# A change to a kernel

A Trainium2 kernel in Tile for eight cores. Each change is traced through the code before it is run; then its result is given, and at the end why.

## The inputs

From the reference program:

~~~python
D_MODEL = 2048
BATCH = 1
SEQ = 256
DEPTH = 1
HEAD_DIM = 128
MOBA_HEADS = 8
MOBA_BLOCK = 256
MOBA_TOPK = 3
MOBA_Q_CHUNK = 32
SB_HEADS = 8
SB_Q_BLOCK = 128
POOL_WINDOWS = (2, 4, 8, 16)
POOL_GROUPS = len(POOL_WINDOWS)
POOL_GROUP = 256
POOL_WIDTH = POOL_GROUP * POOL_GROUPS
MOBA_WIDTH = MOBA_HEADS * HEAD_DIM
SB_WIDTH = SB_HEADS * HEAD_DIM
N_BRANCH = 3
IN_WIDTH = 3 * MOBA_WIDTH + POOL_WIDTH + 3 * SB_WIDTH + N_BRANCH * D_MODEL
D_FF = -(-8 * D_MODEL // (3 * 256)) * 256
REL_BUCKETS = 32
REL_MAX_EXACT = 16
REL_MAX_DIST = 2048
EPS = 1e-6
NEG = -1e30
kernel_name = "hybrid_moba_pool_stickbreak_block"
_drawn_inputs = setup_float32
def setup_float32(seed: int = 0) -> dict:
    key = jax.random.key(0)
    ks = jax.random.split(key, 16)
    nrm = lambda k, shape, fan: jax.random.normal(k, shape, jnp.float32) * (fan ** -0.5)
    return {
        "x": jax.random.normal(ks[0], (BATCH, SEQ, D_MODEL), jnp.float32),
        "norm_mix": 1.0 + 0.02 * jax.random.normal(ks[1], (DEPTH, D_MODEL), jnp.float32),
        "norm_ffn": 1.0 + 0.02 * jax.random.normal(ks[2], (DEPTH, D_MODEL), jnp.float32),
        "w_in": nrm(ks[3], (DEPTH, D_MODEL, IN_WIDTH), D_MODEL),
        "w_pool": nrm(ks[4], (DEPTH, POOL_GROUPS, POOL_GROUP, POOL_GROUP), POOL_GROUP),
        "pool_scale": 1.0 + 0.02 * jax.random.normal(ks[5], (DEPTH, POOL_WIDTH), jnp.float32),
        "w_br_a": nrm(ks[6], (DEPTH, MOBA_WIDTH, D_MODEL), MOBA_WIDTH),
        "w_br_b": nrm(ks[7], (DEPTH, POOL_WIDTH, D_MODEL), POOL_WIDTH),
        "w_br_c": nrm(ks[8], (DEPTH, SB_WIDTH, D_MODEL), SB_WIDTH),
        "w_out": nrm(ks[9], (DEPTH, D_MODEL, D_MODEL), D_MODEL),
        "w_gate": nrm(ks[10], (DEPTH, D_MODEL, D_FF), D_MODEL),
        "w_up": nrm(ks[11], (DEPTH, D_MODEL, D_FF), D_MODEL),
        "w_down": nrm(ks[12], (DEPTH, D_FF, D_MODEL), D_FF),
        "rel_bias": 0.5 * jax.random.normal(ks[13], (MOBA_HEADS, REL_BUCKETS), jnp.float32),
        "norm_final": 1.0 + 0.02 * jax.random.normal(ks[14], (D_MODEL,), jnp.float32),
    }
def setup_float32(seed=0):
    import zlib
    import numpy as np
    out = dict(_drawn_inputs(seed))
    spreads = {}
    factors = {'norm_mix': 4.138, 'norm_ffn': 12.543, 'pool_scale': 6.064, 'norm_final': 7.749}
    for name, (base, spread) in spreads.items():
        noise = np.random.default_rng([zlib.crc32(name.encode()), seed]).standard_normal(out[name].shape)
        drawn = base * np.exp(spread * noise) if base else spread * noise
        out[name] = __import__('jax').numpy.asarray(drawn.astype(out[name].dtype))
    for name, factor in factors.items():
        out[name] = (out[name] * factor).astype(out[name].dtype)
    return out
def setup_inputs():
    return {k: jnp.asarray(v).astype(jnp.bfloat16) for k, v in setup_float32(0).items()}
~~~

## The kernel

This version passes the check below. Lines that stand in the diff are not repeated here, as marked.

~~~python
import math
import ml_dtypes
import numpy as np
import concourse.bass as bass
import concourse.tile as tile
from concourse import mybir
BF = mybir.dt.bfloat16
F32 = mybir.dt.float32
AF = mybir.ActivationFunctionType
ALU = mybir.AluOpType
AX = mybir.AxisListType
ET = mybir.EngineType
A8 = ("core_a", "core_b", "hbm")
GROUPS = [list(range(8))]
D = 2048
EPS = 1e-6
NEG = -1e30
SCALE = 128 ** -0.5
def input_shard_spec():
    col = (None, None, A8)
    return {
        "w_br_a": col,
        "w_br_b": col,
        "w_br_c": col,
        "w_out": col,
        "w_gate": col,
        "w_up": col,
# ... lines 28 to 35 stand in the diff
    n = np.maximum(d, 0)
    nf = np.maximum(n, 1).astype(np.float32)
    large = 16 + (np.log(nf / np.float32(16)) / np.float32(math.log(2048 / 16)) * 16).astype(np.int32)
    return np.where(n < 16, n, np.minimum(large, 31))
def _tables():
    dist = np.arange(384) - 127
    bias = np.zeros((34, 384), np.float32)
    ok = dist >= 0
# ... lines 44 to 56 stand in the diff
        flags[c, :, 1] = 1.0 - fm
        flags[c, :, 2] = -fm
# ... lines 59 to 74 stand in the diff
        P = es.enter_context(tc.sbuf_pool(name="per", bufs=1))
        OV = es.enter_context(tc.sbuf_pool(name="ovl", bufs=1))
        T = es.enter_context(tc.sbuf_pool(name="tmp", bufs=2))
        ACC = es.enter_context(tc.psum_pool(name="acc", bufs=6))
        TP = es.enter_context(tc.psum_pool(name="tps", bufs=2))
        DR = es.enter_context(tc.tile_pool(name="drm", bufs=1, space=bass.MemoryType.DRAM))
        def acc(name):
            return ACC.tile([128, 512], F32, tag="acc", name=name)
        def tps(name, dt=F32):
            return TP.tile([128, 512 if dt == F32 else 1024], dt, tag="tp", name=name)
        yg = [P.tile([128, 8, 256], BF, name=f"yg{j}") for j in range(3)]
        mg = [[P.tile([128, 8, 128], BF, name=f"mg{t}{c}") for c in range(2)] for t in range(2)]
# ... lines 87 to 100 stand in the diff
        biasE = P.tile([34, 384], BF, name="biasE")
        relr = P.tile([32, 2], BF, name="relr")
        cc = es.enter_context(tc.collective(replica_groups=GROUPS, shared_outs=shared, sems=n_sem))
        es.enter_context(tc.manual_schedule(engines={ET.PE, ET.Activation, ET.DVE, ET.SP, ET.Pool}))
        sem_at = [0]
        def send(dst, src, pattern, acquire):
            s = cc.sems[sem_at[0]]
            sem_at[0] += 1
            inc = cc.remote_dma_broadcast_einops(dst, src, remote_sem=s, repeat=pattern)
            cc.wait_inc(s, inc, acquire=[acquire])
        AG = "R p f -> S p R f"
        stream = []
        def load(dst, src, ahead=2.6):
            i = nc.sync.dma_start(out=dst, in_=src)
            queued = 0.0
            for j in range(len(stream) - 1, -1, -1):
                if queued >= ahead or len(stream) - j > 7:
                    tc.add_manual_dep(
                        i.ins, stream[j][0].ins.name,
                        mybir.DependencyInfo(mybir.DependencyClass.Sync, mybir.DependencyReason.DATA),
                        reason="weights stream",
                    )
                    break
                queued += stream[j][1]
            stream.append((i, math.prod(dst.shape) * 2 / 330e3))
            return i
        xt = OV.tile([128, 2, D], BF, name="xt", offset=57344)
        wqkv = OV.tile([128, 16, 3, 256], BF, name="wqkv", offset=0)
        wgt = OV.tile([128, 16, 3, 256], BF, name="wgt", offset=24576)
        wu = OV.tile([128, 16, 256], BF, name="wu", offset=49152)
        wdn = OV.tile([128, 8, 5, 256], BF, name="wdn", offset=0)
# ... lines 132 to 141 stand in the diff
        qkv_base = (pid // 4) * 4096 + (pid % 4) * 256
        w_qkv_v = w_in[:, bass.ds(qkv_base, 3072)].rearrange("(j p) (b c) -> p j b c", p=128, c=1024)[:, :, :, 0:256]
        w_u_v = w_in[:, bass.ds(3072 + (pid // 2) * 256, 256)].rearrange("(j p) c -> p j c", p=128)
        w_g_v = w_in[:, 7168:13312].rearrange("(j p) (b c) -> p j b c", p=128, c=2048)[:, :, :, bass.ds(pid * 256, 256)]
        nc.scalar.dma_start(out=xt[:, :, 0:256], in_=x_v[:, :, 0:256])
        nc.scalar.dma_start(out=idb[:], in_=c_idb[:, :])
        nc.scalar.dma_start(out=g16[:], in_=ins["norm_mix"][0].rearrange("(j p) -> j p", p=128))
# ... lines 149 to 155 stand in the diff
        nc.scalar.dma_start(out=relr[:], in_=ins["rel_bias"].rearrange("h b -> b h"), allow_slow_non_contiguous=True)
        nc.scalar.dma_start(out=biasE[:], in_=c_bias[:, :])
        for i in range(1, 4):
            load(xt[:, :, 512 * i : 512 * i + 512], x_v[:, :, 512 * i : 512 * i + 512], 4.5)
            for k in range(4 * i, 4 * i + 4):
                load(wqkv[:, k], w_qkv_v[:, k], 4.5)
# ... lines 162 to 172 stand in the diff
                load(wgt[:, 4 * i : 4 * i + 4, b], w_g_v[:, 4 * i : 4 * i + 4, b])
        gff = P.tile([128, 2], BF, name="gff")
        load(gff[:], ins["norm_ffn"][0].rearrange("(c p) -> p c", p=128), 4.5)
# ... lines 176 to 183 stand in the diff
        wg_v = ins["w_gate"][0].rearrange("(j p) c -> p j c", p=128)
        wup_v = ins["w_up"][0].rearrange("(j p) c -> p j c", p=128)
        def after(i, producer):
            tc.add_manual_dep(
                i.ins, producer.ins.name,
                mybir.DependencyInfo(mybir.DependencyClass.Sync, mybir.DependencyReason.DATA),
                reason="exchange before weights",
            )
        zer = P.tile([128, 512], BF, name="zer")
        nc.vector.memset(zer[:], 0.0)
        warm = acc("warm")
        for _ in range(5):
            nc.tensor.matmul(warm[:], zer[:, 0:128], zer[:], start=True, stop=True)
        onesf = P.tile([128, 128], F32, name="onesf")
        nc.vector.memset(onesf[:], 1.0)
        epst = P.tile([128, 1], F32, name="epst")
        nc.vector.memset(epst[:], EPS)
        seg = P.tile([128, 384], BF, name="seg")
        nc.vector.memset(seg[:], 1.0)
        nc.vector.memset(seg[:, 128:129], 0.0)
        idf = P.tile([128, 128], F32, name="idf")
        gT = P.tile([128, 16], F32, name="gT")
        gp = tps("gp", BF)
        nc.tensor.transpose(gp[:, 0:16], g16[:], idb[0:16, 0:16])
        nc.vector.tensor_copy(gT[:], gp[:, 0:16])
        nc.vector.tensor_copy(idf[:], idb[:])
        def rstd_of(ssum, n, name):
            r = P.tile([128, n], F32, name=name)
            nc.scalar.activation(r[:], ssum, AF.Ln, bias=epst[:], scale=1.0 / D)
            nc.scalar.activation(r[:], r[:], AF.Exp, scale=-0.5)
            return r
        def across(r, name):
            p = tps(name + "p")
            for t in range(2):
# ... lines 218 to 228 stand in the diff
            nc.tensor.matmul(o, l, r, start=first, stop=last, skip_group_check=True)
        ssx = P.tile([128, 2, 4], F32, name="ssx")
        q_ps, k_ps, v_ps = acc("q"), acc("k"), acc("v")
        def turn(j):
            tp = tps("xtp", BF)
            for kk in range(2):
                k = 2 * j + kk
                for t in range(2):
# ... lines 237 to 243 stand in the diff
                junk = T.tile([128, 512], BF, tag="jk", name=f"jk{t}")
                nc.scalar.activation(junk[:], xs, AF.Square, accum_out=ssx[:, t, i : i + 1])
        def qkv(j):
            for kk in range(2):
                k = 2 * j + kk
# ... lines 249 to 261 stand in the diff
            bvp = tps("bvp")
# ... lines 263 to 273 stand in the diff
        for j in range(8):
            if j == 0:
                qkv(j)
                turn(1)
            else:
                if j < 7:
                    turn(j + 1)
# ... lines 281 to 292 stand in the diff
        nc.vector.tensor_tensor(qT[:], v2(q_ps[:]), two(rB), ALU.mult)
        nc.vector.tensor_tensor(kT[:, :, ::-1], v2(k_ps[:]), two(rB), ALU.mult)
        for t in range(2):
            nc.scalar.activation(vs[:, t, :], v_ps[:, t * 256 : t * 256 + 256], AF.Copy, scale=rstd[:, t : t + 1])
# ... lines 297 to 321 stand in the diff
        s_ps, ab = [None, None], [None, None]
        def scores(h):
            s_ps[h] = s = acc("s")
            mm(s[:, 0:128], qT[:, h, 0:128], kT[:, h, 128:256], True, True)
            mm(s[:, 128:384], qT[:, h, 128:256], kT[:, h, :], False, True)
        def soft(h):
            zm = T.tile([128, 384], F32, name="zm")
            nc.vector.scalar_tensor_tensor(zm[:], s_ps[h][:, 0:384], SCALE, msk[:, h, :], ALU.mult, ALU.add)
            yield
            na = T.tile([128, 384], F32, name="na")
            nc.scalar.activation(na[:], zm[:], AF.Abs)
            yield
            nc.scalar.activation(na[:], na[:], AF.Exp, scale=-1.0)
            yield
            nc.scalar.activation(na[:], na[:], AF.Ln, bias=1.0)
            yield
            mx = T.tile([128, 2], F32, name="mx")
            for i, p in enumerate(parts):
                nc.vector.tensor_reduce(mx[:, i : i + 1], zm[:, p], AX.X, ALU.max)
                yield
            nb = T.tile([128, 2], F32, name="nb")
            nc.vector.tensor_scalar(nb[:], mx[:], nfm, None, ALU.mult)
            yield
            nc.vector.scalar_tensor_tensor(na[:], zm[:], 0.0, na[:], ALU.max, ALU.add)
            yield
            cum = T.tile([128, 384], F32, name="cum")
            nc.vector.tensor_tensor_scan(cum[:], seg[:], na[:], 0.0, ALU.mult, ALU.add)
            yield
            nc.vector.scalar_tensor_tensor(zm[:], cum[:], nfs, zm[:], ALU.mult, ALU.add)
            yield
            ssum = T.tile([128, 2], F32, name="ssum")
            for i, p in enumerate(parts):
                nc.scalar.activation(zm[:, p], zm[:, p], AF.Exp, bias=nb[:, i : i + 1], accum_out=ssum[:, i : i + 1])
                yield
            rs = T.tile([128, 2], F32, name="rs")
            nc.vector.tensor_scalar(rs[:], ssum[:], fm, fs, ALU.mult, ALU.add)
            yield
            nc.vector.reciprocal(rs[:], rs[:])
            yield
            ab[h] = T.tile([128, 384], BF, name="ab")
            for i, p in enumerate(parts):
                nc.vector.tensor_scalar(ab[h][:, p][:, ::-1], zm[:, p], rs[:, i : i + 1], None, ALU.mult)
                yield
        def mix_t(h):
            tp = tps("atp", BF)
            for i in range(3):
                nc.tensor.transpose(tp[:, i * 128 : i * 128 + 128], ab[h][:, i * 128 : i * 128 + 128], idb[:])
            aT = T.tile([128, 384], BF, name="aT")
            nc.vector.tensor_copy(aT[:], tp[:, 0:384])
            return aT
        def mix_y(h, aT):
            y = acc("y")
            mm(y[:, 0:256], vs[:, 0, h * 128 : h * 128 + 128], aT[:, 0:256], True, False)
            mm(y[:, 128:256], vs[:, 1, h * 128 : h * 128 + 128], aT[:, 256:384], False, True)
            nc.vector.tensor_copy(ysend[h][:], y[:, 0:256])
            send(yg[h][:], ysend[h][:], AG, yg[h][:])
        sg = P.tile([128, 3, 2, 256], BF, name="sg")
        gz = OV.tile([128, 3, 2, 256], F32, name="gz", offset=57344)
        g_ps = {}
        def gates(b, c, ks=range(16)):
# ... lines 382 to 388 stand in the diff
        scores(0)
        scores(1)
        both = [soft(0), soft(1)]
        for _ in range(3):
            next(both[0])
        pool_in(range(8, 16))
        for n in range(100):
# ... lines 396 to 406 stand in the diff
        aT0 = mix_t(0)
        pool_y()
        gates(0, 1, range(0, 8))
        mix_y(0, aT0)
        aT1 = mix_t(1)
        gates(0, 1, range(8, 16))
        mix_y(1, aT1)
        gates_out(0)
        nc.scalar.preload_act_table_set("sigmoid_and_others")
        for b in (1, 0):
            nc.scalar.activation(sg[:, b], gz[:, b], AF.Sigmoid)
        gates(2, 0)
        gates(2, 1)
        gates_out(2)
        nc.scalar.activation(sg[:, 2], gz[:, 2], AF.Sigmoid)
        nc.scalar.preload_act_table_set("natural_log_exp_and_others")
        gffF = P.tile([128, 2], F32, name="gffF")
# ... lines 424 to 430 stand in the diff
        cut = halves
        rest = [(k, b, v) for k in range(4) for b, v in ((0, wg_v), (1, wup_v))]
        def load_rest(n, producer):
            for _ in range(n):
                k, b, v = rest.pop(0)
                s = slice(4 * k, 4 * k + 4)
                ld = load(wgu1[:, s, b], v[:, s, 0:256])
                if producer is not None:
                    after(ld, producer)
        load_rest(3, None)
# ... lines 441 to 447 stand in the diff
            ts = halves[t]
            for c in range(2):
                b_ps = {b: acc("br") for b in (0, 2)}
                for b, rs_ in ((0, range(0, 8, 2)), (2, range(0, 8, 2)), (0, range(1, 8, 2)), (2, range(1, 8, 2))):
                    for r in rs_:
                        w = wbr[0] if b == 0 else wbr[1]
                        mm(b_ps[b][:, 0:128], w[:, r, cut[c]], yg[r % 2][:, (b // 2) * 4 + r // 2, ts], r == 0, r == 7)
                tb = {b: T.tile([128, 128], F32, tag=f"tb{b}", name=f"tb{b}") for b in (0, 2)}
                nc.vector.tensor_tensor(tb[0][:], b_ps[0][:, 0:128], sg[:, 0, c, ts], ALU.mult)
                nc.vector.tensor_tensor(tb[0][:], tb[0][:], tbp[:, c, ts], ALU.add)
                nc.vector.tensor_tensor(tb[2][:], b_ps[2][:, 0:128], sg[:, 2, c, ts], ALU.mult)
                done = nc.vector.tensor_tensor(ms[t][c][:], tb[0][:], tb[2][:], ALU.add)
                send(mg[t][c][:], ms[t][c][:], AG, mg[t][c][:])
                if t == 0:
                    load_rest(1, done)
        for t in range(2):
            h_ps = [acc("h") for c in range(2)]
# ... lines 465 to 470 stand in the diff
                    mm(o, wout[:, k, cut[c]], mg[t][k % 2][:, k // 2, :], False, k == 15)
# ... lines 472 to 478 stand in the diff
        load_rest(len(rest), done)
        for i in range(4):
            s = slice(4 * i, 4 * i + 4)
            for b, v in ((0, wg_v), (1, wup_v)):
                ld = load(wgu2[:, s, b], v[:, s, 256:704])
        gfb = P.tile([128, 256], BF, name="gfb")
        load(gfb[:], ins["norm_final"][:].partition_broadcast(128))
        wd_v = ins["w_down"][0].rearrange("(r f) n -> r f n", f=704)
        wd5 = wd_v[:, 0:640, :].rearrange("r (i p) n -> p r i n", p=128)
        for i in range(3):
            load(wdn[:, :, i], wd5[:, :, i])
        gu_ps = {}
        def ffn_mm(tiles, hv, ks):
            for k in ks:
                for i in tiles:
                    w, off = (wgu1, i * 128) if i < 2 else (wgu2, (i - 2) * 128)
                    first = i not in gu_ps
                    if first:
                        gu_ps[i] = acc("gu")
                    for b in range(2):
                        if hv is None:
                            o = v2(gu_ps[i][:, b * 256 : b * 256 + 256])
                            m = hg[:, k // 2, :, cut[k % 2]]
                        else:
                            o = gu_ps[i][:, b * 256 + hv * 128 : b * 256 + hv * 128 + 128]
                            m = hg[:, k // 2, hv, cut[k % 2]]
                        mm(o, w[:, k, b, off : off + 128], m, first and b == 0, k == 15)
# ... lines 506 to 516 stand in the diff
            if i >= 3:
                after(load(wdn[:, :, i], wd5[:, :, i]), done)
        order = range(16)
        ffn_mm((0, 1), 0, order[:8])
        sp_ = tps("ssp")
        for t in range(2):
            for c in range(2):
                mm(sp_[:, t : t + 1], sqs[t][:, c, :], onesf[:, 0:1], t == 0 and c == 0, c == 1)
        nc.vector.tensor_copy(sss[:], sp_[:, 0:2])
        send(ssg[:], sss[:], AG, ssg[:])
        ffn_mm((0, 1), 0, order[8:])
        ffn_mm((0, 1), 1, range(16))
        st2 = P.tile([128, 2], F32, name="st2")
        nc.vector.tensor_reduce(st2[:], ssg[:].rearrange("p r t -> p t r"), AX.X, ALU.add)
        r2 = rstd_of(st2[:], 2, "r2")
        nc.scalar.preload_act_table_set("silu_and_others")
        rB2 = across(r2, "rB2")
        ffn_out(0)
        ffn_out(1)
        ffn_mm((2, 3), None, range(16))
        ffn_out(2)
        nc.gpsimd.tensor_copy(wgh[:], wgu2[:, :, :, 384:448])
        ffn_out(3)
        ffn_mm((4,), None, range(16))
        ffn_out(4)
        ps = acc("gu")
        for k in range(16):
            nc.tensor.matmul(
                v2(ps[:, 0:256]), wgh[:, k].rearrange("p b c -> p (b c)"),
# ... lines 546 to 574 stand in the diff
            nc.vector.tensor_tensor(fsd[:, 0 : n // 2].bitcast(BF), d_ps[:, 0:n], gfb[:, cs], ALU.mult)
            junk = T.tile([128, 256], F32, tag="f1k", name="fjk")
# ... lines 577 to 586 stand in the diff
        for hlf in range(2):
            rsl = slice(hlf * 4, hlf * 4 + 4)
            nc.vector.tensor_scalar(obs[0][:, rsl, :], finA[:, rsl, 0:128].bitcast(BF), rfA[:], None, ALU.mult)
# ... lines 590 to 596 stand in the diff
        nc.vector.tensor_tensor(sfB[:, 1:2], sfB[:, 0:1], sfB[:, 1:2], ALU.add)
        rfB = rstd_of(sfB[:, 1:2], 1, "rfB")
        for q, eng in ((0, nc.sync), (2, nc.scalar), (1, nc.sync), (3, nc.sync)):
            rsl = slice(2 * q, 2 * q + 2)
            for c in range(2):
                o, i_ = obs[1][:, rsl, endc[c]], finB[c][:, rsl, 0 : (endc[c].stop - endc[c].start) // 2].bitcast(BF)
                if q == 2:
                    nc.scalar.activation(o, i_, AF.Copy, scale=rfB[:])
                else:
                    nc.vector.tensor_scalar(o, i_, rfB[:], None, ALU.mult)
            eng.dma_start(out=out[128:256, q * 512 : q * 512 + 512], in_=obs[1][:, rsl, :].rearrange("p r c -> p (r c)"))
~~~

## The check

Each version is built for the chip and then run in the instruction-level simulator with its race detector on. The run must end, and the outputs must be finite and agree with the reference within bounds. A version can fail by a data race, a semaphore race, a deadlock, NaN or inf, wrong values, a read of memory that it has not written, or a refusal by the build. The simulator fills memory that was never written with NaN and refuses most reads of bytes that still belong to an earlier tile. Tile gives a tile its slot at its first write; tiles of one tag take their slots in the order in which the code first writes them, while other ready work may be reordered; a deadlock over slots is found when the kernel is built.

## Change 1, to the kernel above

~~~diff
--- before.py
+++ after.py
@@ -28,8 +28,8 @@
         "w_down": col,
         "norm_ffn": (None, A8),
         "norm_final": (A8,),
-        "w_pool": (None, ("core_a", "core_b"), None, "hbm"),
-        "pool_scale": (None, A8),
+        "w_pool": (None, ("core_a", "core_b"), None, None),
+        "pool_scale": (None, ("core_a", "core_b")),
         "rel_bias": (("core_b", "hbm"), None),
     }
 def _bucket(d):
@@ -44,13 +44,11 @@
     bias[_bucket(dist)[ok], np.arange(384)[ok]] = 1.0
     bias[32, 127] = NEG
     bias[33, ~ok] = NEG
-    t = np.arange(256)
-    pool = np.zeros((4, 256, 256), np.float32)
-    for g, w in enumerate((2, 4, 8, 16)):
-        cnt = np.minimum(t + 1, w).astype(np.float32)
-        inside = (t[:, None] <= t[None, :]) & (t[:, None] > t[None, :] - w)
-        pool[g] = inside / cnt[None, :] - np.eye(256)
-    flags = np.zeros((8, 128, 8), np.float32)
+    inv = np.zeros((8, 128, 128), np.float32)
+    for c in range(8):
+        t = np.arange(128) + (c % 2) * 128
+        inv[c] = 1.0 / np.minimum(t + 1, 2 << (c // 2)).astype(np.float32)
+    flags = np.zeros((8, 128, 12), np.float32)
     for c in range(8):
         fm = 1.0 if c < 4 else 0.0
         flags[c, :, 0] = fm
@@ -59,16 +57,18 @@
         flags[c, :, 3] = fm - 1.0
         flags[c, 32, 4:6] = 1.0 - fm
         flags[c, 33, 4:6] = 1.0
-    return bias, pool, flags
+        flags[c, :, 8:12] = np.arange(4) <= c // 2
+    return bias, inv, flags
 def kernel(tc, ins, outs):
     nc = tc.nc
     bf = ml_dtypes.bfloat16
-    bias_np, pool_np, flags_np = _tables()
+    bias_np, inv_np, flags_np = _tables()
     c_bias = nc.inline_tensor(bias_np.astype(bf), name="c_bias")
-    c_pool = nc.inline_tensor(pool_np.reshape(1024, 256).astype(bf), name="c_pool")
-    c_flags = nc.inline_tensor(flags_np.reshape(1024, 8), name="c_flags")
+    c_inv = nc.inline_tensor(inv_np.reshape(1024, 128), name="c_inv")
+    c_flags = nc.inline_tensor(flags_np.reshape(1024, 12), name="c_flags")
     c_idb = nc.inline_tensor(np.eye(128, dtype=np.float32).astype(bf), name="c_idb")
     pid = nc.sync.partition_id()
+    pid_g = nc.gpsimd.partition_id()
     out = outs[0][0]
     from contextlib import ExitStack
     with ExitStack() as es:
@@ -87,14 +87,14 @@
         hg = P.tile([128, 8, 2, 256], BF, name="hg")
         ssg = P.tile([128, 8, 2], F32, name="ssg")
         ag = [P.tile([128, 8, 256], BF, name=f"ag{i}") for i in range(5)]
-        agh = P.tile([64, 8, 256], BF, name="agh")
+        agh = P.tile([128, 8, 256], BF, name="agh")
         finA = P.tile([128, 8, 129], F32, name="finA")
         endc = (slice(0, 192), slice(192, 256))
         finB = [P.tile([128, 8, n], F32, name=f"finB{n}") for n in (97, 33)]
         sfB = P.tile([128, 2], F32, name="sfB")
         n_sem = 3 + 4 + 4 + 1 + 6 + 3
         shared = [
-            *(y[:] for y in yg), *(m[:] for mt in mg for m in mt), hg[:], ssg[:], *(a[:] for a in ag), agh[:], finA[:], *(f[:] for f in finB),
+            *(y[:] for y in yg), *(m[:] for mt in mg for m in mt), hg[:], ssg[:], *(a[:] for a in ag), agh[0:64], finA[:], *(f[:] for f in finB),
         ]
         g16 = P.tile([16, 128], BF, name="g16")
         idb = P.tile([128, 128], BF, name="idb")
@@ -132,10 +132,11 @@
         wgu2 = OV.tile([128, 16, 2, 448], BF, name="wgu2", offset=24576 + 4096)
         wbr = [OV.tile([128, 8, 256], BF, name=f"wbr{j}", offset=4096 * j) for j in range(3)]
         wout = OV.tile([128, 16, 256], BF, name="wout", offset=12288)
-        wgu1 = P.tile([128, 16, 2, 256], BF, name="wgu1")
-        wdnh = OV.tile([64, 8, 256], BF, name="wdnh", offset=20480)
+        wgu1 = OV.tile([128, 16, 2, 256], BF, name="wgu1", offset=74240)
+        wdnh = OV.tile([128, 4, 256], BF, name="wdnh", offset=20480)
         wgh = OV.tile([128, 16, 2, 64], BF, name="wgh", offset=57344)
-        xT = OV.tile([128, 16, 256], BF, name="xT", offset=65536)
+        xT = OV.tile([128, 16, 272], BF, name="xT", offset=65536)
+        xh = OV.tile([128, 16, 144], BF, name="xh", offset=74240)
         obs = [OV.tile([128, 8, 256], BF, name=f"ob{t}", offset=65536 + 4096 * t) for t in range(2)]
         x_v = ins["x"][0].rearrange("(t p) d -> p t d", p=128)
         w_in = ins["w_in"][0]
@@ -149,7 +150,7 @@
         nc.scalar.dma_start(out=xt[:, :, 256:512], in_=x_v[:, :, 256:512])
         load(wqkv[:, 0], w_qkv_v[:, 0], 4.5)
         load(wqkv[:, 1], w_qkv_v[:, 1], 4.5)
-        flg = P.tile([128, 8], F32, name="flg")
+        flg = P.tile([128, 12], F32, name="flg")
         load(flg[:], c_flags[bass.ds(pid * 128, 128), :], 4.5)
         for k in range(2, 4):
             load(wqkv[:, k], w_qkv_v[:, k], 4.5)
@@ -162,11 +163,11 @@
         nc.scalar.preload_act_table_set("natural_log_exp_and_others")
         for i in range(2):
             load(wu[:, 8 * i : 8 * i + 8], w_u_v[:, 8 * i : 8 * i + 8])
-        plA = P.tile([128, 2, 256], BF, name="plA")
-        load(plA[:], c_pool[bass.ds((pid // 2) * 256, 256), :].rearrange("(t p) n -> p t n", p=128))
-        wpl = P.tile([128, 2, 128], BF, name="wpl")
+        inv = P.tile([128, 128], F32, name="inv")
+        load(inv[:], c_inv[bass.ds(pid * 128, 128), :])
+        wpl = P.tile([128, 2, 256], BF, name="wpl")
         load(wpl[:], ins["w_pool"][0, 0].rearrange("(c p) n -> p c n", p=128))
-        psc = P.tile([128, 1], BF, name="psc")
+        psc = P.tile([128, 2], BF, name="psc")
         load(psc[:], ins["pool_scale"][0].rearrange("(c p) -> p c", p=128), 4.5)
         for b in (1, 0, 2):
             for i in range(4):
@@ -176,8 +177,6 @@
         for j, n in ((2, "w_br_b"), (0, "w_br_a"), (1, "w_br_c")):
             for i in range(2):
                 load(wbr[j][:, 4 * i : 4 * i + 4], ins[n][0].rearrange("(j p) c -> p j c", p=128)[:, 4 * i : 4 * i + 4])
-        xo = P.tile([128, 2, 256], BF, name="xo")
-        load(xo[:], x_v[:, :, bass.ds(pid * 256, 256)])
         w_out_v = ins["w_out"][0].rearrange("(j p) c -> p j c", p=128)
         for i in range(4):
             load(wout[:, 4 * i : 4 * i + 4], w_out_v[:, 4 * i : 4 * i + 4])
@@ -218,11 +217,11 @@
                 dg = T.tile([128, 128], F32, name="dg")
                 nc.vector.tensor_scalar(dg[:], idf[:], r[:, t : t + 1], None, ALU.mult)
                 nc.tensor.matmul(p[:, t * 128 : t * 128 + 128], onesf[:], dg[:], start=True, stop=True)
-            b = P.tile([128, 256], F32, name=name)
-            nc.vector.tensor_copy(b[:], p[:, 0:256])
+            b = P.tile([128, 272], F32, name=name)
+            nc.vector.tensor_copy(b[:, 16:272], p[:, 0:256])
             return b
         def two(b):
-            return b[:].unsqueeze(1).to_broadcast([128, 2, 256])
+            return b[:, 16:272].unsqueeze(1).to_broadcast([128, 2, 256])
         def v2(ap):
             return ap.rearrange("p (c f) -> p c f", c=2)
         def mm(o, l, r, first, last):
@@ -237,7 +236,7 @@
                     nc.tensor.transpose(tp[:, kk * 256 + t * 128 : kk * 256 + t * 128 + 128], xt[:, t, k * 128 : k * 128 + 128], idb[:])
             for kk in range(2):
                 k = 2 * j + kk
-                nc.vector.tensor_scalar(xT[:, k, :], tp[:, kk * 256 : kk * 256 + 256], gT[:, k : k + 1], None, ALU.mult)
+                nc.vector.tensor_scalar(xT[:, k, 16:272], tp[:, kk * 256 : kk * 256 + 256], gT[:, k : k + 1], None, ALU.mult)
         def squares(i):
             for t in range(2):
                 xs = xt[:, t, 512 * i : 512 * i + 512]
@@ -249,13 +248,13 @@
                 st, sp = k == 0, k == 15
                 for b, ps in ((0, q_ps), (1, k_ps)):
                     for h in range(2):
-                        mm(ps[:, h * 256 : h * 256 + 256], wqkv[:, k, b, h * 128 : h * 128 + 128], xT[:, k, :], st and h == 0, sp)
+                        mm(ps[:, h * 256 : h * 256 + 256], wqkv[:, k, b, h * 128 : h * 128 + 128], xT[:, k, 16:272], st and h == 0, sp)
                 for t in range(2):
-                    mm(v_ps[:, t * 256 : t * 256 + 256], xT[:, k, t * 128 : t * 128 + 128], wqkv[:, k, 2, :], st and t == 0, sp)
+                    mm(v_ps[:, t * 256 : t * 256 + 256], xT[:, k, 16 + t * 128 : 144 + t * 128], wqkv[:, k, 2, :], st and t == 0, sp)
         relT = P.tile([34, 2], BF, name="relT")
-        bv = DR.tile([2, 384], F32, name="bv")
-        bvs = P.tile([2, 384], F32, name="bvs")
-        msk = P.tile([128, 2, 384], F32, name="msk")
+        bv = DR.tile([2, 384], BF, name="bv")
+        bvs = P.tile([2, 384], BF, name="bvs")
+        msk = P.tile([128, 2, 384], BF, name="msk")
         def distances():
             nc.vector.tensor_scalar(relT[0:32, :], relr[:], flg[0:32, 0:1], None, ALU.mult)
             nc.vector.tensor_copy(relT[32:34, :], flg[32:34, 4:6])
@@ -263,11 +262,11 @@
             nc.tensor.matmul(bvp[0:2, 0:384], relT[:], biasE[:], start=True, stop=True)
             nc.scalar.copy(bvs[:], bvp[0:2, 0:384])
             nc.gpsimd.dma_start(out=bv[:], in_=bvs[:])
-            for h in range(2):
-                row = bv[h : h + 1, :]
-                skew = bass.AP(tensor=row.tensor, offset=row.offset, ap=[[1, 128], [1, 256]])
-                nc.gpsimd.dma_start(out=msk[:, h, 128:384], in_=skew)
-            nc.gpsimd.tensor_copy(msk[:, :, 0:128], msk[:, :, 128:256])
+        def masks():
+            row = bv[0:1, :]
+            skew = bass.AP(tensor=row.tensor, offset=row.offset, ap=[[1, 128], [384, 2], [1, 256]])
+            nc.gpsimd.dma_start(out=msk[:, :, 128:384], in_=skew)
+        nc.gpsimd.memset(xT[:, :, 0:16], 0.0)
         turn(0)
         for _ in range(2):
             nc.tensor.matmul(warm[:], zer[:, 0:128], zer[:], start=True, stop=True)
@@ -281,12 +280,22 @@
                 qkv(j)
             if j == 1:
                 distances()
+            if j == 3:
+                masks()
+            ks = slice(2 * j, 2 * j + 2)
+            nc.gpsimd.tensor_copy(xh[:, ks, :], xT[:, ks, bass.ds((pid_g % 2) * 128, 144)])
             if j % 2:
                 squares(j // 2)
+        nc.gpsimd.tensor_copy(msk[:, :, 0:128], msk[:, :, 128:256])
+        xo = P.tile([128, 2, 256], BF, name="xo")
+        nc.gpsimd.tensor_copy(xo[:], xt[:, :, bass.ds(pid_g * 256, 256)])
         ss2 = P.tile([128, 2], F32, name="ss2")
         nc.vector.tensor_reduce(ss2[:], ssx[:], AX.X, ALU.add)
         rstd = rstd_of(ss2[:], 2, "rstd")
         rB = across(rstd, "rB")
+        nc.gpsimd.memset(rB[:, 0:16], 0.0)
+        rBh = P.tile([128, 144], F32, name="rBh")
+        nc.gpsimd.tensor_copy(rBh[:], rB[:, bass.ds((pid_g % 2) * 128, 144)])
         qT = P.tile([128, 2, 256], BF, name="qT")
         kT = P.tile([128, 2, 256], BF, name="kT")
         vs = P.tile([128, 2, 256], BF, name="vs")
@@ -297,25 +306,34 @@
         u_ps = acc("u")
         def pool_in(ks):
             for k in ks:
-                for t in range(2):
-                    mm(u_ps[:, t * 256 : t * 256 + 256], xT[:, k, t * 128 : t * 128 + 128], wu[:, k, :], k == 0 and t == 0, k == 15)
-        us = P.tile([128, 2, 256], BF, name="us")
-        pT = P.tile([128, 2, 256], BF, name="pT")
+                for c in range(2):
+                    mm(u_ps[:, c * 144 : c * 144 + 144], wu[:, k, c * 128 : c * 128 + 128], xh[:, k, :], k == 0 and c == 0, k == 15)
+        pT = P.tile([128, 2, 128], BF, name="pT")
         ysend = [P.tile([128, 256], BF, name=f"ys{j}") for j in range(3)]
-        def pool_out():
-            pp = acc("pp")
-            for c in range(2):
-                mm(pp[:, c * 256 : c * 256 + 256], us[:, 0, c * 128 : c * 128 + 128], plA[:, 0, :], c == 0, False)
-                mm(pp[:, c * 256 + 128 : c * 256 + 256], us[:, 1, c * 128 : c * 128 + 128], plA[:, 1, 128:256], False, True)
-            nc.scalar.copy(pT[:], v2(pp[:]))
-            return pp
+        def pool_sum():
+            uT = OV.tile([128, 2, 144], F32, name="uT", offset=74240 + 4608)
+            nc.vector.tensor_tensor(uT[:], v2(u_ps[:, 0:288]), rBh[:].unsqueeze(1).to_broadcast([128, 2, 144]), ALU.mult)
+            sums = [OV.tile([128, 2, 144], F32, name=f"sum{i}", offset=74240 + 4608 + 1152 * (i + 1)) for i in range(2)]
+            cur, lo = uT, 0
+            for j in range(4):
+                d, new = 1 << j, sums[j % 2]
+                lo += d
+                nc.gpsimd.scalar_tensor_tensor(
+                    new[:, :, lo:], cur[:, :, lo - d : 144 - d], flg[:, 8 + j : 9 + j], cur[:, :, lo:], ALU.mult, ALU.add
+                )
+                cur = new
+            mean = sums[0]
+            nc.gpsimd.tensor_tensor(mean[:, :, 16:], cur[:, :, 16:], inv[:].unsqueeze(1).to_broadcast([128, 2, 128]), ALU.mult)
+            nc.gpsimd.tensor_tensor(pT[:], mean[:, :, 16:], uT[:, :, 16:], ALU.subtract)
         def pool_y():
             yp = acc("yp")
-            for c in range(2):
-                nc.tensor.matmul(yp[:, 0:256], wpl[:, c, :], pT[:, c, :], start=c == 0, stop=c == 1)
-            pscF = P.tile([128, 1], F32, name="pscF")
+            for o in range(2):
+                for c in range(2):
+                    mm(yp[:, o * 128 : o * 128 + 128], wpl[:, c, o * 128 : o * 128 + 128], pT[:, c, :], o == 0 and c == 0, c == 1)
+            pscF = P.tile([128, 2], F32, name="pscF")
             nc.vector.tensor_copy(pscF[:], psc[:])
-            nc.vector.tensor_scalar(ysend[2][:], yp[:, 0:256], pscF[:], None, ALU.mult)
+            for o in range(2):
+                nc.vector.tensor_scalar(ysend[2][:, o * 128 : o * 128 + 128], yp[:, o * 128 : o * 128 + 128], pscF[:, o : o + 1], None, ALU.mult)
             send(yg[2][:], ysend[2][:], AG, yg[2][:])
         fm, fs, nfm, nfs = (flg[:, i : i + 1] for i in range(4))
         parts = (slice(0, 128), slice(128, 384))
@@ -382,7 +400,7 @@
             if c == 0 and ks[0] == 0:
                 g_ps[b] = acc("g")
             for k in ks:
-                mm(g_ps[b][:, c * 256 : c * 256 + 256], wgt[:, k, b, c * 128 : c * 128 + 128], xT[:, k, :], k == 0 and c == 0, k == 15)
+                mm(g_ps[b][:, c * 256 : c * 256 + 256], wgt[:, k, b, c * 128 : c * 128 + 128], xT[:, k, 16:272], k == 0 and c == 0, k == 15)
         def gates_out(b):
             nc.vector.tensor_tensor(gz[:, b], v2(g_ps[b][:]), two(rB), ALU.mult)
         pool_in(range(0, 8))
@@ -396,11 +414,9 @@
             for g in list(both):
                 if next(g, "end") == "end":
                     both.remove(g)
-            if n == 5:
-                for t in range(2):
-                    nc.scalar.activation(us[:, t, :], u_ps[:, t * 256 : t * 256 + 256], AF.Copy, scale=rstd[:, t : t + 1])
+            if n == 8:
+                pool_sum()
         gates(1, 0)
-        pool_out()
         gates(1, 1)
         gates(0, 0)
         gates_out(1)
@@ -424,7 +440,8 @@
         nc.vector.tensor_copy(gffF[:], gff[:])
         ms = [[P.tile([128, 128], BF, name=f"ms{t}{c}") for c in range(2)] for t in range(2)]
         hs = [[P.tile([128, 128], BF, name=f"hs{t}{c}") for c in range(2)] for t in range(2)]
-        h2T = P.tile([128, 2, 2, 128], F32, name="h2T")
+        h2hi = P.tile([128, 2, 2, 128], BF, name="h2hi")
+        h2lo = P.tile([128, 2, 2, 128], BF, name="h2lo")
         sss = P.tile([128, 2], F32, name="sss")
         sqs = []
         halves = (slice(0, 128), slice(128, 256))
@@ -441,7 +458,8 @@
         bp = acc("bp")
         for c in range(2):
             for r in range(8):
-                mm(bp[:, c * 256 : c * 256 + 256], wbr[2][:, r, cut[c]], yg[2][:, r, :], c == 0 and r == 0, r == 7)
+                y = yg[2][:, r - r % 2 : r - r % 2 + 2, cut[r % 2]]
+                mm(v2(bp[:, c * 256 : c * 256 + 256]), wbr[2][:, r, cut[c]], y, c == 0 and r == 0, r == 7)
         tbp = P.tile([128, 2, 256], F32, name="tbp")
         nc.vector.tensor_tensor(tbp[:], v2(bp[:]), sg[:, 1], ALU.mult)
         for t in range(2):
@@ -465,6 +483,7 @@
             for c in range(2):
                 mm(h_ps[c][:, 0:128], xo[:, t, cut[c]], idb[:], True, False)
             sq = T.tile([128, 2, 128], F32, tag="f1k", name="sq")
+            lows = []
             for c in range(2):
                 o = h_ps[c][:, 0:128]
                 for k in (*range(0, 16, 2), *range(1, 16, 2)):
@@ -472,7 +491,11 @@
                 done = nc.vector.tensor_scalar(hs[t][c][:], o, gffF[:, c : c + 1], None, ALU.mult)
                 send(hg[:, :, t, cut[c]], hs[t][c][:], AG, hg[:, :, t, cut[c]])
                 nc.scalar.activation(sq[:, c, :], o, AF.Square)
-                nc.scalar.copy(h2T[:, c, t, :], o)
+                nc.scalar.copy(h2hi[:, c, t, :], o)
+                lows.append((o, c, t))
+            for o, c, t in lows:
+                nc.vector.tensor_tensor(h2lo[:, c, t, :], o, h2hi[:, c, t, :], ALU.subtract)
+            for c in range(2):
                 if (t, c) in ((0, 1), (1, 0)):
                     load_rest(1, done)
             sqs.append(sq)
@@ -506,11 +529,11 @@
         def ffn_out(i):
             ps = gu_ps[i]
             gzf = T.tile([128, 256], F32, tag="gz", name="fgz")
-            nc.vector.tensor_tensor(gzf[:], ps[:, 0:256], rB2[:], ALU.mult)
+            nc.vector.tensor_tensor(gzf[:], ps[:, 0:256], rB2[:, 16:272], ALU.mult)
             sl = T.tile([128, 256], BF, name="fsl")
             nc.scalar.activation(sl[:], gzf[:], AF.Silu)
             uz = T.tile([128, 256], BF, name="fuz")
-            nc.vector.tensor_tensor(uz[:], ps[:, 256:512], rB2[:], ALU.mult)
+            nc.vector.tensor_tensor(uz[:], ps[:, 256:512], rB2[:, 16:272], ALU.mult)
             a = T.tile([128, 256], BF, name="fa")
             done = nc.vector.tensor_tensor(a[:], sl[:], uz[:], ALU.mult)
             send(ag[i][:], a[:], AG, ag[i][:])
@@ -546,29 +569,33 @@
                 hg[:, k // 2, :, (k % 2) * 128 : (k % 2) * 128 + 128], start=k == 0, stop=k == 15,
             )
         gzf = T.tile([128, 256], F32, tag="gz", name="fgz")
-        nc.vector.tensor_tensor(gzf[0:64, :], ps[0:64, 0:256], rB2[0:64, :], ALU.mult)
+        nc.vector.tensor_tensor(gzf[0:64, :], ps[0:64, 0:256], rB2[0:64, 16:272], ALU.mult)
         sl = T.tile([128, 256], BF, name="fsl")
         nc.scalar.activation(sl[0:64, :], gzf[0:64, :], AF.Silu)
         nc.scalar.preload_act_table_set("natural_log_exp_and_others")
         uz = T.tile([128, 256], BF, name="fuz")
-        nc.vector.tensor_tensor(uz[0:64, :], ps[64:128, 0:256], rB2[64:128, :], ALU.mult)
+        nc.vector.tensor_tensor(uz[0:64, :], ps[64:128, 0:256], rB2[64:128, 16:272], ALU.mult)
         a = T.tile([128, 256], BF, name="fa")
         done = nc.vector.tensor_tensor(a[0:64, :], sl[0:64, :], uz[0:64, :], ALU.mult)
-        after(load(wdnh[:], wd_v[:, 640:704, :].rearrange("r p n -> p r n")), done)
-        send(agh[:], a[0:64, :], AG, agh[:])
-        steps = [(i, r) for i in range(6) for r in range(8)]
-        def down(d_ps, t, cs):
+        for e in range(2):
+            after(load(wdnh[64 * e : 64 * e + 64], wd_v[e::2, 640:704, :].rearrange("r p n -> p r n")), done)
+        send(agh[0:64], a[0:64, :], AG, agh[0:64])
+        nc.sync.dma_start(out=agh[64:128, 0:8:2, :], in_=agh[0:64, 1:8:2, :])
+        def residual(d_ps, t, cs):
             for c in range(2):
                 lo, hi = max(cs.start, 128 * c), min(cs.stop, 128 * c + 128)
-                if lo < hi:
-                    mm(d_ps[:, lo - cs.start : hi - cs.start], h2T[:, c, t, :], idf[:, lo - 128 * c : hi - 128 * c], lo == cs.start, False)
-            for n, (i, r) in enumerate(steps):
-                last = n == len(steps) - 1
-                o = d_ps[:, 0 : cs.stop - cs.start]
+                for h2 in (h2hi, h2lo):
+                    if lo < hi:
+                        mm(d_ps[:, lo - cs.start : hi - cs.start], h2[:, c, t, :], idb[:, lo - 128 * c : hi - 128 * c], lo == cs.start and h2 is h2hi, False)
+        def down(d_ps, t, cs, tiles):
+            o = d_ps[:, 0 : cs.stop - cs.start]
+            for i in tiles:
                 if i == 5:
-                    mm(o, agh[:, r, halves[t]], wdnh[:, r, cs], False, last)
+                    for r in range(4):
+                        mm(o, agh[:, 2 * r, halves[t]], wdnh[:, r, cs], False, r == 3)
                 else:
-                    mm(o, ag[i][:, r, halves[t]], wdn[:, r, i, cs], False, last)
+                    for r in range(8):
+                        mm(o, ag[i][:, r, halves[t]], wdn[:, r, i, cs], False, False)
         def ship(d_ps, cs, fin, name):
             n = cs.stop - cs.start
             fsd = P.tile([128, n // 2 + 1], F32, name=name)
@@ -577,10 +604,14 @@
             nc.scalar.activation(junk[:, 0:n], d_ps[:, 0:n], AF.Square, accum_out=fsd[:, n // 2 : n // 2 + 1])
             send(fin[:], fsd[:], AG, fin[:])
         d0 = acc("d")
-        down(d0, 0, slice(0, 256))
+        d1 = acc("d")
+        residual(d0, 0, slice(0, 256))
+        down(d0, 0, slice(0, 256), range(4))
+        residual(d1, 1, endc[0])
+        down(d1, 1, endc[0], range(2))
+        down(d0, 0, slice(0, 256), (4, 5))
         ship(d0, slice(0, 256), finA, "fsdA")
-        d1 = acc("d")
-        down(d1, 1, endc[0])
+        down(d1, 1, endc[0], range(2, 6))
         sfA = P.tile([128, 1], F32, name="sfA")
         nc.vector.tensor_reduce(sfA[:], finA[:, :, 128:129].rearrange("p r o -> p o r"), AX.X, ALU.add)
         rfA = rstd_of(sfA[:], 1, "rfA")
@@ -590,7 +621,8 @@
             nc.sync.dma_start(out=out[0:128, hlf * 1024 : hlf * 1024 + 1024], in_=obs[0][:, rsl, :].rearrange("p r c -> p (r c)"))
         ship(d1, endc[0], finB[0], "fsdB0")
         d2 = acc("d")
-        down(d2, 1, endc[1])
+        residual(d2, 1, endc[1])
+        down(d2, 1, endc[1], range(6))
         ship(d2, endc[1], finB[1], "fsdB1")
         nc.vector.tensor_reduce(sfB[:, 0:1], finB[0][:, :, 96:97].rearrange("p r o -> p o r"), AX.X, ALU.add)
         nc.vector.tensor_reduce(sfB[:, 1:2], finB[1][:, :, 32:33].rearrange("p r o -> p o r"), AX.X, ALU.add)
~~~

### Trace

1. Hunks in order.
- Sharding: `w_pool` and `pool_scale` split four ways.
- Tables: `inv` [8,128,128]; flags grow to 12 columns.
- Setup: `c_inv`, `pid_g`.
- `agh` becomes [128,8,256], shared as `agh[0:64]`.
- Overlay: `wgu1` at 74240, `wdnh` [128,4,256], `xT` 272 wide, new `xh`.
- Loads: `inv`, `wpl` [128,2,256], `psc` [128,2]; the `xo` load is removed.
- `across`, `two`, `turn`, `qkv`: data at columns 16:272.
- `bv`, `bvs`, `msk` in bf16; one skewed DMA in `masks()`.
- Pool-engine copies into `xh`, `xo`, `rBh`.
- Pool branch: `u_ps` as 2x144 columns, `pool_sum`, two-part `pool_y`; `pp` is gone.
- `bp` reads pairs of senders.
- `h2T` splits into `h2hi` and `h2lo`.
- Tail: `agh` repack, `residual`/`down` split, `d0` and `d1` interleaved.

2. Sharding. Core c holds group c//2, matching `3072 + (pid // 2) * 256` for `wu`. `ins["w_pool"][0, 0]` is [256,256], which gives `wpl` [128,2,256]. `pool_scale` gives 256 values, hence [128,2]. Both shapes match.

3. Overlay bytes. `xT`: 65536 + 16·272·2 = 74240. `xh`: 16·144·2 = 4608, ending at 78848. `uT` 78848–80000, `sum0` 80000–81152, `sum1` 81152–82304. `wgu1`: 74240–90624, over `xh`, `uT` and both sums. Does a weight load overwrite them early? The first `wgu1` write is `load_rest(3, None)`, written after `pool_in`, `pool_sum` and `pool_y`. Tile makes it wait for those tiles' accessors, none of which needs a later SP load. No cycle. `xt` ends at 65536, `obs` at 73728, `wdnh` occupies 20480–22528 above `wout`'s end.

4. Space. The overlay grows by 90624−73728 = 16896; `P` loses 16384 for `wgu1`. `msk` −1536, `bvs` −768, `us` −1024, `pT` −512, `plA` to `inv` −512, `wpl` +512, `rBh` +576, `rB`/`rB2` +128. `h2hi` plus `h2lo` equals `h2T`. The sum is below the previous one.

5. Halo. `memset(xT[:, :, 0:16], 0.0)` precedes the copies. For an even core `ds(0,144)` reads 16 zeros and tokens 0–127. For an odd core `ds(128,144)` reads columns 128–271, tokens 112–255, ending exactly at 272. At j=0 `ks` is 0:2 and `turn(0)` has run; at j=3, 6:8 was written by `turn(3)` in trip 2; at j=7, 14:16 by `turn(7)` in trip 6. All 16 slices of `xh` are filled before `pool_in`.

6. `rB` is written at 16:272 by DVE and at 0:16 by `memset(rB[:, 0:16], 0.0)`; `rBh` then reads either window. `rB2[:, 0:16]` stays unwritten: is it read? Every use printed is `rB2[..., 16:272]`. Those NaN bytes are never touched.

7. `xo` copies `xt[:, :, ds(pid_g*256,256)]`, greatest end 2048. `xt` holds raw x; `gT` is applied only in `xT`. `gz` reuses 57344 later, and the copy is tracked as a reader of `xt`. The bytes equal those of the removed DMA.

8. Masks. `bv` is [2,384]; the skew `[[1,128],[384,2],[1,256]]` reaches 127+384+255 = 766, below 768. Is the row order right? `msk[p,h,128+f]` = `bv[h,p+f]`, as before. DMA write to DMA read is not ordered by the queue, since the Trainium skill's DMA page requires the completion semaphore; Tile tracks tile `bv` through `row.tensor`. bf16 holds the one-hot selected biases exactly, and −1e30 rounds harmlessly. The Pool copy into `msk[:, :, 0:128]` follows the DMA and precedes `soft`.

9. `pool_sum`. The multiply has one PSUM operand, `u_ps`; the Pool engine touches SBUF only. j=0: d=1, lo=1, writes `sum0[1:]`. j=1: d=2, lo=3, reads `sum0[1:142]` and `sum0[3:]`, writes `sum1[3:]`. j=2: d=4, lo=7, reads from `sum1[3]`. j=3: d=8, lo=15, reads from `sum0[7]`, writes `sum1[15:]`. Unwritten heads are never read. Flags `arange(4) <= c // 2` give windows 2, 4, 8, 16. `mean` overwrites `sum0`, which is dead by then, and `inv` uses token (c%2)·128+i. The result is mean minus u, the removed matrix's formula. Each Pool instruction reads the same partitions its own core wrote, so the cross-core staleness does not arise. Whether the build takes `scalar_tensor_tensor` on that engine the Trainium skill does not say; SBUF fp32 operands with a [128,1] scalar break no stated rule.

10. Is `pool_sum` reached? The softmax generator has 16 yields; n==8 falls in the 100 trips as printed, after `pool_in(range(8, 16))`. No early break is printed. It is called once, before `pool_y`.

11. PSUM. `u_ps` uses 288 columns. First flag at k=0, c=0 only; c=1 finds cleared bits and overwrites. `yp`: o=0,c=0 starts, o=1 overwrites then adds. That matches the bank-wide clear on the Trainium skill's PSUM page. Removing `pp` frees one slot in `acc`.

12. Exchange. `ysend[2]` holds [feature, (o, token)]. For r=5, `yg[2][:, 4:6, cut[1]]` takes group 2's odd feature half from both token cores, [128,2,128], against weight chunk 5. Output columns are c·256 plus tokens 0–255. Correct.

13. Residual. ACT writes `h2hi`, then DVE writes `h2lo` from PSUM minus `h2hi`; Tile orders the same-bank accesses. hi+lo keeps about 16 bits. For `endc[0]`, c=0 covers 0:128 and c=1 covers 128:192, one start. For `endc[1]`, c=0 is skipped and c=1 starts at 192. `load_rest` still pops 3+2+2, leaving one.

14. `agh`. Remote writes land in partitions 0–63; the SP DMA writes 64–127 from `agh[0:64, 1:8:2, :]`, four slots each side. Is it read before arrival? `send` waits with `acquire=[agh[0:64]]`, which Tile sees as the write before the DMA. Matmul r: slot 2r with low rows rank 2r and high rows rank 2r+1; `wd_v[e::2]` puts ranks e+2r on rows 64e. Both halves are written. SP has no earlier load depending on this DMA, so every core can send before waiting.

15. Down. `d0` takes tiles 0–3, then 4, 5; `d1` takes 0–1, then 2–5; `d2` takes all six. Each covers tiles 0–5 once, after its own residual, in its own bank. `d0` is read only after tile 5. Two live `d` slots fit in six, as earlier `gu` tiles are read out.

16. Weighing. Every suspicion closed. The riskiest new access is the overlay of `wgu1` on `xh`, `uT` and the sums, closed by the placement of `load_rest(3, None)` after their readers. The remaining doubt is builder acceptance of the Pool-engine `scalar_tensor_tensor` and register-offset copies. The forecast is a pass.

Verdict before the run: it passes the check (chance of passing: 77 in 100).

### Result

The version was refused by the build.

~~~text
ValueError: I-543: Engine Pool is invalid for TensorScalarPtr instruction. Must be DVE. A scalar_tensor_tensor runs only on the Vector engine (DVE), and the compiler refuses the program. Use nc.vector.scalar_tensor_tensor
~~~

## Trying a fix

The build refuses a `TensorScalarPtr` instruction on Pool and says that a `scalar_tensor_tensor` runs only on the Vector engine (DVE). Change 1 brings one in: `pool_sum` calls `nc.gpsimd.scalar_tensor_tensor(` inside `for j in range(4)`, so four such instructions go to Pool, each with the scalar `flg[:, 8 + j : 9 + j]`. Step 9 weighed the operands and left the engine open. Memory placement is not at issue, as `cur`, `new` and `flg` all lie in SBUF. A repair can keep the four doubling steps and issue them on the engine that has the instruction. Changing that one call does this. The two `tensor_tensor` calls after the loop and the copies and memsets on Pool are other instructions, which the message does not name. The remaining printed calls of `scalar_tensor_tensor`, in `soft`, already use `nc.vector`.

~~~diff
--- before.py
+++ after.py
@@ -319,5 +319,5 @@
                 d, new = 1 << j, sums[j % 2]
                 lo += d
-                nc.gpsimd.scalar_tensor_tensor(
+                nc.vector.scalar_tensor_tensor(
                     new[:, :, lo:], cur[:, :, lo - d : 144 - d], flg[:, 8 + j : 9 + j], cur[:, :, lo:], ALU.mult, ALU.add
                 )
~~~

The only printed `scalar_tensor_tensor` on Pool moves to DVE with the same operands, so the sums keep their values. `uT` is already written by DVE, and Tile orders the Pool reader of `sum1` after the loop. No tile, slot or byte is added. All inputs start at partition 0. The risk is a second fault that the refusal hid, such as the Pool copies at `pid_g` offsets or the `agh` repack. A pass is more likely than not. Chance of passing: 73 in 100.

The patched version passed the check.

The run confirms that the refusal is gone and that the version passes the check; it was not run on a chip. The patch cures the fault and adds no order for its own sake. It gives up the Pool placement of the four sums, which now share the DVE queue with `soft`. No other printed line needs the same repair.

## Why change 1 failed

The deciding rule is which engine has the instruction, and it comes from the build's message. The location and the shape of the operands cannot make up for an engine that lacks the form. Before the change the window averages were a matrix product: `pool_out` multiplied `us` by `plA` on TensorE, and the printed `scalar_tensor_tensor` calls were all in `soft`, on `nc.vector`. The rule was therefore met throughout the printed code.

On a chip. The build refuses this version, so no program exists and nothing reaches a chip.

The trace in hindsight. Step 9 went wrong. It came to the deciding line and wrote that SBUF operands with a [128,1] scalar break "no stated rule", then let the engine question stand open; step 16 repeated the doubt and still forecast a pass. It treated a legal memory and shape as enough for the Pool engine.

The printed code gave a strong hint. The calls of this form in `soft` are all `nc.vector.scalar_tensor_tensor`, and the printed Pool instructions before the change are copies and DMAs, with no arithmetic. An open question about four new instructions on a new engine deserved more weight than the forecast gave it.

Step 16 grouped the register-offset copies with this doubt. Those copies stand unchanged in the patched version, which builds and passes. The recounts of the overlay offsets and the window sums in steps 3 and 9 hold.

To carry over. When a change puts arithmetic on `nc.gpsimd`, check each operation's form against its permitted engines, apart from its operands. A `scalar_tensor_tensor` must be issued on `nc.vector`, even where a `tensor_tensor` beside it is accepted on Pool.
